# A change to a kernel

A Trainium2 kernel in raw Bass. Each change is traced through the code before it is run; then its result is given, and at the end why.

## The inputs

From the reference program:

~~~python
D_MODEL = 1024
BATCH = 1
SEQ = 256
DEPTH = 4
HEAD_DIM = 64
N_HEADS = D_MODEL // HEAD_DIM
D_FF = 2816
NORM_EPS = 1e-6
N_MIXERS = 3
REL_BUCKETS = 32
REL_MAX_DIST = 1024
QBLK = 128
A_KV_HEADS = 2
A_WINDOW = 128
B_KV_GROUPS = 4
CMP_LEN = 32
CMP_STRIDE = 16
CMP_HIDDEN = 256
SLC_BLK = 64
SLC_TOPK = 16
B_WINDOW = 512
B_QCHUNK = 128
MOBA_BLK = 256
MOBA_TOPK = 3
MOBA_QCHUNK = 64
NEG = -1e30
TINY = 1e-30
A_IN = N_HEADS * HEAD_DIM + 2 * A_KV_HEADS * HEAD_DIM
B_IN = N_HEADS * HEAD_DIM + 6 * B_KV_GROUPS * HEAD_DIM + 3 * N_HEADS
C_IN = 3 * N_HEADS * HEAD_DIM
N_A_LAYERS = (DEPTH + 2) // 3
N_B_LAYERS = (DEPTH + 1) // 3
N_C_LAYERS = DEPTH // 3
DEPTH_2 = 1
GRID_W = 64
N_Q_HEADS = 8
N_KV_HEADS = 2
GQA_GROUP = N_Q_HEADS // N_KV_HEADS
ATTN_W = N_Q_HEADS * HEAD_DIM
KV_W = N_KV_HEADS * HEAD_DIM
Q_BLOCK = 128
ROPE_THETA = 10000.0
SSD_HEAD_DIM = 64
SSD_HEADS = 8
SSD_W = SSD_HEADS * SSD_HEAD_DIM
SSD_GROUPS = 2
HEADS_PER_GROUP = SSD_HEADS // SSD_GROUPS
def setup_inputs(seed=0):
    out = dict(first_inputs(seed))
    for name, value in second_inputs(seed + 1).items():
        if name != "x":
            out[name + "_2"] = value
    return out
def setup_inputs(seed=0):
    import zlib
    import numpy as np
    out = dict(_drawn_inputs(seed))
    spreads = {}
    factors = {'norm_mix_w_2': 8.0,
     'b_gate_2': 8.0,
     'q_norm_w_2': 8.0,
     'k_norm_w_2': 8.0,
     'conv_b_2': 8.0,
     'dt_bias_2': 3.019,
     'd_skip_2': 81.421,
     'ssd_norm_w_2': 8.0,
     'norm_ffn_w_2': 7.272,
     'b_router_group_2': 8.0,
     'b_router_expert_2': 33.271}
    for name, (base, spread) in spreads.items():
        noise = np.random.default_rng([zlib.crc32(name.encode()), seed]).standard_normal(out[name].shape)
        drawn = base * np.exp(spread * noise) if base else spread * noise
        out[name] = __import__('jax').numpy.asarray(drawn.astype(out[name].dtype))
    for name, factor in factors.items():
        out[name] = (out[name] * factor).astype(out[name].dtype)
    return out
~~~

## The kernel

This version passes the check below. Parts that the changes do not touch are left out, as marked.

~~~python
from contextlib import ExitStack
import numpy as np
import concourse.bass as bass
from concourse import mybir
F32 = mybir.dt.float32
F32R = mybir.dt.float32r
I32 = mybir.dt.int32
ALU = mybir.AluOpType
ACT = mybir.ActivationFunctionType
AX = mybir.AxisListType.X
P = 128
SEQ = 256
NT = SEQ // P
D = 1024
KT = D // P
# ... lines 16 to 22 left out
EPS = 1e-6
# ... lines 24 to 26 left out
RING = 3
SLOT = 3 * KT * PAIR
# ... lines 29 to 53 left out
SLOTS = 5 * P
# ... lines 55 to 100 left out
def block_list(which=None):
    blocks = []
    for i in range(4):
        blocks.append(dict(kind="ffn", layer=i, sub=0))
        blocks.append(dict(kind="ABCA"[i], layer=i, j=i // 3))
        blocks.append(dict(kind="ffn", layer=i, sub=1))
    blocks.append(dict(kind="H"))
    blocks.append(dict(kind="moe"))
    return blocks if which is None else [blocks[i] for i in which]
def expert_units():
    slots, units = [], []
    big = iter(range(2 * 4))
    def slot(pos, j):
# ... lines 114 to 116 left out
        for T in tiles:
            units.append(dict(u=len(units), n=n, T=T, e=j // 2, first=j == 0, last=j == 7,
# ... lines 119 to 126 left out
        self.kind = kind
# ... lines 128 to 134 left out
class Semaphores:
    def __init__(self, nc, ctx):
        def some(names):
            return [ctx.enter_context(nc.semaphore(n)) for n in names.split()]
        self.raw0, self.raw1, self.raw2, self.slots_used = \
            some("raw0 raw1 raw2 slots_used")
        self.gain1, self.x_in, self.consts_in = \
            some("gain1 x_in consts_in")
        self.bias_rows_in, self.bias_tab, self.bias_ps, self.bias_sum, self.bias_rows_out, self.bias_in = \
            some("bias_rows_in bias_tab bias_ps bias_sum bias_rows_out bias_in")
# ... lines 145 to 152 stand in the diff
            some("x_tr hk_hi hk_lo r2_ps r2_bc")
        self.gu_hi, self.dn_hi, self.gu_lo, self.dn_lo, self.gu_done, self.silu = \
            some("gu_hi dn_hi gu_lo dn_lo gu_done silu")
        self.gate_cross, self.up_cross, self.gate_sum, self.up_sum = some("gate_cross up_cross gate_sum up_sum")
        self.gate_scaled, self.up_scaled, self.hid_done, self.hid_hi, self.hid_lo, self.down_done = \
            some("gate_scaled up_scaled hid_done hid_hi hid_lo down_done")
        self.proj, self.evac_act, self.evac_dve = \
            some("proj evac_act evac_dve")
        self.scores, self.sbias, self.smax, self.sexp, self.coef, self.psc = \
            some("scores sbias smax sexp coef psc")
        self.pT, self.pT_sb, self.oPV, self.oT_sb = \
            some("pT pT_sb oPV oT_sb")
        self.cmp_small, self.z2, self.gelu, self.chidT_ps = \
            some("cmp_small z2 gelu chidT_ps")
        self.chidT, self.kcb_ps, self.kcb, self.s_cmp, self.cmp_arg, self.cmp_exp = \
            some("chidT kcb_ps kcb s_cmp cmp_arg cmp_exp")
        self.pc, = some("pc")
        self.h_rows, self.h_small, self.h_sq, self.h_rope, self.h_qk_ps, self.h_qT = \
            some("h_rows h_small h_sq h_rope h_qk_ps h_qT")
        self.h_kT, self.h_ao, self.h_conv, self.h_silu, self.h_dtarg = \
            some("h_kT h_ao h_conv h_silu h_dtarg")
        self.h_dtexp, self.h_dta, self.h_acol_ps, self.h_cb_ps, self.h_xt_ps, self.h_row = \
            some("h_dtexp h_dta h_acol_ps h_cb_ps h_xt_ps h_row")
        self.h_acol, self.h_cb, self.h_xtok, self.h_rinv, self.h_ssdT = \
            some("h_acol h_cb h_xtok h_rinv h_ssdT")
        self.h_arg, self.h_exp, self.h_y, self.h_yss, self.h_yn, self.h_yT_ps = \
            some("h_arg h_exp h_y h_yss h_yn h_yT_ps")
        self.h_yT, self.h_so, self.h_merge2, self.h_mT_ps, self.h_mT_act, self.h_mT_dve, self.h_zs = \
            some("h_yT h_so h_merge2 h_mT_ps h_mT_act h_mT_dve h_zs")
        self.h_w_sum, self.h_bias_row = some("h_w_sum h_bias_row")
        self.e_small, self.e_lg, self.e_arg, self.e_exp, self.e_comb = \
            some("e_small e_lg e_arg e_exp e_comb")
        self.e_turn_act, self.e_turn_dve, self.e_x_hi, self.e_x_lo = \
            some("e_turn_act e_turn_dve e_x_hi e_x_lo")
        self.e_group, self.e_count, self.e_order, self.e_place, self.e_gather = \
            some("e_group e_count e_order e_place e_gather")
        self.e_h_hi, self.e_h_lo, self.e_weights_ps, self.e_weights, self.e_rows, self.e_back = \
            some("e_h_hi e_h_lo e_weights_ps e_weights e_rows e_back")
        self.e_gu_half, self.e_hid_tr, self.e_y_hi, self.e_y_lo = \
            some("e_gu_half e_hid_tr e_y_hi e_y_lo")
        self.chain_act, self.chain_dve, self.out_done = \
            some("chain_act chain_dve out_done")
class Program:
    def __init__(self, nc, ins, out, blocks, ctx):
        self.nc, self.ins, self.out, self.blocks = nc, ins, out, blocks
# ... lines 198 to 202 left out
    def number_fills(self):
        fill = 0
        for b in self.blocks:
            b["fill0"] = fill
            fill += {"ffn": NPAIR, "moe": NEXP * DEXP // PAIR, "A": 5, "B": 9, "C": 8, "H": 12}[b["kind"]]
    def map_memory(self):
# ... lines 209 to 222 left out
        self.xs = new("x_scaled", [P, NT, D])
# ... lines 224 to 230 left out
        self.gain = [new(f"gain{i}", [P, D]) for i in range(2)]
# ... lines 232 to 235 left out
        self.hT_hi, self.hT_lo = self.hT_both[:, :, 0, :], self.hT_both[:, :, 1, :]
        self.gu_hi = new("gu_hi", [P, 2, 2 * KT, P], F32R)
        self.gu_lo = new("gu_lo", [P, 2, 2 * KT, P], F32R)
        self.dn_hi = new("down_hi", [P, 2, D], F32R)
        self.dn_lo = new("down_lo", [P, 2, D], F32R)
        self.sg = new("silu_gate", [P, 2, SEQ])
        self.hid = new("hidden", [P, 2, SEQ])
# ... lines 243 to 326 left out
        spare = self.raw_at + 4 * SLOT * ((moe["fill0"] + 2) % RING if moe else 0)
# ... lines 328 to 358 left out
        self.st = new("stats", [P, 64])
# ... lines 360 to 367 left out
        self.psum = self.ctx.enter_context(nc.psum_tensor("psum_all", [P, 8, 512], F32))
        self.ident = self.cst[:, C_ID:C_ID + P]
# ... lines 370 to 376 left out
        self.sem = Semaphores(self.nc, self.ctx)
# ... lines 378 to 380 left out
        ins = self.ins
# ... lines 382 to 446 left out
    def mixer_layout(self, b):
        ins, kind = self.ins, b["kind"]
        loads, items = [], []
        def cols(w, *ranges):
# ... lines 451 to 503 left out
        elif kind == "C":
            w = ins["c_w_in"][0]
            vs, qs, ks = [], [], []
            vs.append(cols(w, (2 * D, 512)))
            for c in range(2):
                qs.append(cols(w, (512 * c, 512)))
                ks.append(cols(w, (D + 512 * c, 512)))
            vs.append(cols(w, (2 * D + 512, 512)))
# ... lines 512 to 524 left out
        else:
            w = ins["w_in_2"][0]
            c0 = H_QK + 128 + SSD_W
            f = cols(w, (c0, 4 * P))
            for t in range(4):
                T(f, t * P, None)
            f = cols(w, (c0 + 4 * P, 2 * P + 2 * SSD_H))
# ... lines 532 to 534 left out
            f = cols(w, (H_QK, 128 + SSD_W))
            N(f, 128, SSD_W, [self.z[:, a, :] for a in range(NT)], silu=True)
            N(f, 0, 128, [self.v[:, a, 0:128] for a in range(NT)])
            f = cols(w, (0, H_QK))
# ... lines 539 to 541 left out
            for g in range(4):
                f = cols(w, (c0 + 512 * g, 512))
# ... lines 544 to 555 left out
        sem = self.sem.chain_dve if name == "dve" else self.sem.chain_act
        ins.then_inc(sem, 1)
        engine.wait_ge(sem, self.chain[name])
    def plink(self, pool, ins):
        self.chain["pool"] += 1
        ins.then_inc(self.sem.mean_sq, 1)
        pool.wait_ge(self.sem.mean_sq, self.chain["pool"])
# ... lines 563 to 565 left out
def stream_weights(K, sp):
    ins = K.ins
    def wait_free(n):
        if n >= RING:
# ... lines 570 to 574 left out
            elif how == "y":
                sp.wait_ge(K.sem.y_done, 4 * (k + 1))
# ... lines 577 to 592 left out
    for b in K.blocks:
        n0 = b["fill0"]
        if b["kind"] == "ffn":
# ... lines 596 to 650 left out
def mixer_parts(K, load, slot):
    cuts = [(0, 3), (3, 6), (6, 8)]
    if load[0] == "cols":
# ... lines 654 to 661 left out
    view = slot[:, 0:nr * width].rearrange("p (r f) -> p r f", r=nr)
    src = w.rearrange("(r p) f -> p r f", p=P)
    third = [(0, nr // 3), (nr // 3, 2 * nr // 3), (2 * nr // 3, nr)]
    return [(view[:, a:b, :], src[:, r0 + a:r0 + b, :]) for a, b in third]
def store_x(K, sp):
# ... lines 667 to 673 stand in the diff
    return b is not None and b["kind"] == "ffn"
def x_order(b):
# ... lines 676 to 687 stand in the diff
    nc = K.nc
    n = ss.shape[1]
    v, y, t = (K.nt[:, i, 0:n] for i in range(3))
    def link(i):
        K.link(dve, "dve", i)
    link(nc.vector.tensor_scalar(v, ss, inv_n, EPS, ALU.mult, ALU.add))
# ... lines 694 to 702 left out
PRE_SS, PRE_V, PRE_R, POST_SS, POST_V, POST_R = 16, 20, 24, 32, 36, 40
def pool_pre(K, pool, b):
    nc, n, st = K.nc, b["n"], K.st
    v = st[:, PRE_V:PRE_V + NT]
    pool.wait_ge(K.sem.x_sq, 4 * (n + 1))
    K.plink(pool, nc.gpsimd.tensor_tensor(v, st[:, PRE_SS:PRE_SS + NT], st[:, PRE_SS + NT:PRE_SS + 2 * NT], ALU.add))
    K.plink(pool, nc.gpsimd.tensor_scalar(v, v, 1.0 / D, EPS, ALU.mult, ALU.add))
    nc.gpsimd.tensor_tensor(st[:, PRE_R:PRE_R + NT], v, K.minus_half.to_broadcast([P, NT]), ALU.pow)\
        .then_inc(K.sem.r_pre, NT)
def pool_post(K, pool, b):
    if not has_post(b):
        return
# ... lines 715 to 724 stand in the diff
def y_half(K, h, a):
    return K.psum[:, 2 * a + h, :]
def half(h):
    return slice(h * 512, (h + 1) * 512)
def act_x_square(K, act, b, h, a):
    wait_x(K, act, b, h, a)
    K.nc.scalar.activation(K.xs[:, a, half(h)], K.x[:, a, half(h)], ACT.Square,
                           accum_out=K.st[:, PRE_SS + NT * h + a:PRE_SS + NT * h + a + 1]).then_inc(K.sem.x_sq, 1)
# ... lines 733 to 764 stand in the diff
    K.nc.vector.scalar_tensor_tensor(out=K.hT_lo[:, k, :], in0=turned_k(K, k), scalar=g,
                                     in1=K.hT_hi[:, k, :].bitcast(F32), op0=ALU.mult, op1=ALU.subtract)\
        .then_inc(K.sem.hk_lo, 1)
def dve_into_folded(K, dve, prev, b):
    if prev is None:
        for k in range(4):
            dve_low_h(K, dve, b, k)
        dve_lo_gu(K, dve, 0, b["fill0"] % RING, b["tile0"] + 1)
        for k in range(4, KT):
# ... lines 774 to 790 stand in the diff
    f, T0, F0 = b["t"], b["tile0"], b["fill0"]
    def high(k):
        g = K.gcol[:, f * KT + k:f * KT + k + 1]
        act.wait_ge(K.sem.x_tr, KT * f + k + 1)
        K.nc.scalar.activation(K.hT_hi[:, k, :] if folds(b) else K.hT[:, k, :], turned_k(K, k), ACT.Copy, scale=g)\
            .then_inc(K.sem.hk_hi, 1)
    if prev is None:
        act.wait_ge(K.sem.gcol, 1)
        for k in range(4):
            high(k)
        for h, a in x_order(b):
            act_x_square(K, act, b, h, a)
        act_split_gu(K, act, 0, F0 % RING, 16 * (F0 + 1))
        for k in range(4, KT):
            high(k)
        act_split_gu(K, act, 1, F0 % RING, 16 * (F0 + 1))
        act_split_dn(K, act, 0, F0 % RING, 16 * (F0 + 1), None)
# ... lines 808 to 825 stand in the diff
        K.nc.tensor.matmul(K.psum[:, 7, SEQ:2 * SEQ], K.ident, K.cst[:, 0:SEQ], start=True, stop=True)
# ... lines 827 to 840 stand in the diff
        ins = K.nc.tensor.matmul(K.psum[:, 4, a * P:(a + 1) * P],
                                 K.st[:, PRE_R + a:PRE_R + a + 1].to_broadcast([P, P]), K.ident,
                                 start=True, stop=True)
    ins.then_inc(K.sem.r2_ps, 1)
def pool_gains(K, pool, b):
    n = b["n"]
# ... lines 847 to 853 stand in the diff
def raw_gu(K, slot, t):
    r = K.raw[:, slot, :] if isinstance(slot, int) else K.raw[:, bass.ds(slot, 1), :].rearrange("p a s -> p (a s)")
    return r[:, 0:2 * KT * PAIR].rearrange("p (k f) -> p k f", f=PAIR)[:, :, t * P:(t + 1) * P]
def raw_dn(K, slot, t):
    r = K.raw[:, slot, :] if isinstance(slot, int) else K.raw[:, bass.ds(slot, 1), :].rearrange("p a s -> p (a s)")
    o = 2 * KT * PAIR + t * D
    return r[:, o:o + D]
def act_split_gu(K, act, t, slot, landed):
    act.wait_ge(K.sem_raw[0], landed)
    act.wait_ge(K.sem_raw[1], landed)
    K.nc.scalar.activation(K.gu_hi[:, t, :, :], raw_gu(K, slot, t), ACT.Copy).then_inc(K.sem.gu_hi, 1)
# ... lines 865 to 869 left out
def dve_lo_gu(K, dve, t, slot, done):
    dve.wait_ge(K.sem.gu_hi, done)
    K.nc.vector.tensor_tensor(K.gu_lo[:, t, :, :], raw_gu(K, slot, t), K.gu_hi[:, t, :, :].bitcast(F32),
                              ALU.subtract).then_inc(K.sem.gu_lo, 1)
# ... lines 874 to 877 left out
def act_ffn(K, act, b):
    nc, T0, F0, n = K.nc, b["tile0"], b["fill0"], b["n"]
# ... lines 880 to 883 left out
    def silu(t, done, free, first=False):
        gate, up = (0, 2) if first else (4 + 2 * t, 5 + 2 * t)
# ... lines 886 to 891 left out
        nc.scalar.activation(K.sg[:, t, :], K.sg[:, t, :], ACT.Silu).then_inc(K.sem.silu, 1)
    s0, s1 = F0 % RING, (F0 + 1) % RING
    silu(0, T0 + 1, T0 if T0 else None, first=True)
# ... lines 895 to 914 left out
    after = K.blocks[n + 1] if n + 1 < len(K.blocks) else None
# ... lines 916 to 918 left out
    if folds(after):
# ... lines 920 to 923 left out
    if folds(after):
        split_gu(1, F1 % RING, 16 * (F1 + 1))
def dve_ffn(K, dve, b):
    nc, T0, F0 = K.nc, b["tile0"], b["fill0"]
# ... lines 928 to 931 left out
    def times_up(t, done, first=False):
        gate, up = (K.psum[:, 0, 0:SEQ], K.psum[:, 2, 0:SEQ]) if first else \
            (K.psum[:, 4 + 2 * t, 0:SEQ], K.psum[:, 5 + 2 * t, 0:SEQ])
        dve.wait_ge(K.sem.gate_cross, done)
        nc.vector.tensor_tensor(K.sg[:, t, :], gate, K.cross[:, 0, :], ALU.add).then_inc(K.sem.gate_sum, 1)
        dve.wait_ge(K.sem.gate_sum, done)
        nc.vector.tensor_tensor(K.sg[:, t, :], K.sg[:, t, :], K.r2_bc[:, :], ALU.mult).then_inc(K.sem.gate_scaled, 1)
# ... lines 939 to 944 left out
        nc.vector.tensor_tensor(K.hid[:, t, :], K.sg[:, t, :], K.us[:, t, :], ALU.mult).then_inc(K.sem.hid_done, 1)
    def lo_hid(t, done):
        dve.wait_ge(K.sem.hid_hi, done)
        nc.vector.tensor_tensor(K.hid_lo[:, t, :], K.hid[:, t, :], K.hid_hi[:, t, :].bitcast(F32),
# ... lines 949 to 951 left out
    times_up(0, T0 + 1, first=True)
# ... lines 953 to 969 left out
    after = K.blocks[b["n"] + 1] if b["n"] + 1 < len(K.blocks) else None
# ... lines 971 to 974 left out
    if folds(after):
# ... lines 976 to 978 left out
    if folds(after):
        lo_gu(1, F1 % RING, T1 + 2)
def pool_ffn(K, pool, b):
    nc, T0 = K.nc, b["tile0"]
    def high(t, done, dn_free):
        pool.wait_ge(K.sem.hid_done, done)
        if dn_free is not None:
            pool.wait_ge(K.sem.down_done, dn_free)
        nc.gpsimd.tensor_tensor(K.hid_hi[:, t, :], K.hid[:, t, :], K.one.to_broadcast([P, SEQ]), ALU.mult)\
            .then_inc(K.sem.hid_hi, 1)
    high(0, T0 + 1, None)
    high(1, T0 + 2, None)
    with pool.Fori(1, b["pairs"]) as i:
        t0, tm, t1, t2 = (pool.snap(i * 2 + (T0 + k)) for k in (0, -1, 1, 2))
        high(0, t1, tm)
        high(1, t2, t0)
def pe_ffn(K, pe, b):
    nc, T0, f = K.nc, b["tile0"], b["f"]
    def products(out, t, j, k):
        w_hi, w_lo = K.gu_hi[:, t, j, :], K.gu_lo[:, t, j, :]
        nc.tensor.matmul(out, w_hi, K.hT_both[:, k, :, :].rearrange("p c s -> p (c s)"), start=k == 0, stop=False)
        return nc.tensor.matmul(out[:, 0:SEQ], w_lo, K.hT_hi[:, k, :], start=False, stop=k == KT - 1)
    def first_tile():
# ... lines 1002 to 1012 stand in the diff
                ins = products(K.psum[:, 2 * part, :], 0, part * KT + k, k)
        ins.then_inc(K.sem.gu_done, 1)
    def gate_up(t, lo_done, bank_free, rstd=False):
        pe.wait_ge(K.sem.gu_lo, lo_done)
        if bank_free is not None:
            pe.wait_ge(K.sem.up_sum, bank_free)
# ... lines 1019 to 1025 stand in the diff
    def down(t, lo_done, first=False, last=False):
        pe.wait_ge(K.sem.dn_lo, lo_done)
        pe.wait_ge(K.sem.hid_lo, lo_done)
        for a in range(NT):
            h_hi, h_lo = (h[:, t, a * P:(a + 1) * P] for h in (K.hid_hi, K.hid_lo))
            for half in range(2):
                out = K.psum[:, 2 * a + half, :]
                d_hi, d_lo = (d[:, t, half * 512:(half + 1) * 512] for d in (K.dn_hi, K.dn_lo))
                nc.tensor.matmul(out, h_hi, d_hi, start=first, stop=False)
                nc.tensor.matmul(out, h_hi, d_lo, start=False, stop=False)
                ins = nc.tensor.matmul(out, h_lo, d_hi, start=False, stop=last)
                if last:
                    ins.then_inc(K.sem.y_done, 1)
# ... lines 1039 to 1041 left out
    gate_up(1, T0 + 2, None, rstd=True)
    down(0, T0 + 1, first=True)
# ... lines 1044 to 1052 left out
    pe.wait_ge(K.sem.y_done, 4 * (b["n"] + 1))
    pe.nop().then_inc(K.sem.down_done, 1)
def wait_evac(K, eng, b, q):
    it = b["items"][q]
    eng.wait_ge(K.sem.evac_act if it["by"] == "act" else K.sem.evac_dve, it["ev"])
def units_of(b):
# ... lines 1059 to 1063 left out
    for u, (a, quad, s) in enumerate(order):
        scored = s < 2
        units.append(dict(a=a, quad=quad, s=s, si=si if scored else None, q=u, u=u, stage=u // 8, first=True, last=True,
# ... lines 1067 to 1073 left out
def pe_mixer(K, pe, b):
# ... lines 1075 to 1085 left out
        it, bank = items[q], item_bank(q)
# ... lines 1087 to 1101 left out
    def scores(x):
# ... lines 1103 to 1106 left out
        for t in range(2):
            for half in range(2):
                hs = slice(half * HD, (half + 1) * HD)
# ... lines 1110 to 1114 left out
    def transposes(x):
# ... lines 1116 to 1118 left out
        if x["si"] is None:
            pe.wait_ge(K.sem.pc, NT)
            for r in range(4):
                ins = nc.tensor.transpose(K.psum[0:N_CMP, 4, r * P:(r + 1) * P],
                                          K.pc[:, x["a"], h0 + r, :], K.ident)
        else:
            pe.wait_ge(K.sem.psc, S0 + x["si"] + 1)
            for j in range(x["nk"] // P):
                for r in range(4):
                    ins = nc.tensor.transpose(K.psum[:, 4 + j, r * P:(r + 1) * P],
                                              K.SQ(x)[:, r, j * P:(j + 1) * P], K.ident)
# ... lines 1130 to 1137 left out
        bank, nj = 6 + u % 2, x["nk"] // P
        for half in range(2):
# ... lines 1140 to 1164 left out
        a, half = first_half[g]
# ... lines 1166 to 1171 left out
        ins = output(0, a, half)
        if g == 3:
            ins.then_inc(K.sem.slots_used, 1)
    keep_clock(K, KEEP_LAST)
    pe_turn_x(K, pe, b, 0)
    for k in range(KT):
        if k == 3:
            pe.wait_ge(K.sem.hk_hi, KT * turn + k + 1)
            pe_turn_x(K, pe, b, 1)
        pe.wait_ge(K.sem.hk_hi, KT * turn + k + 1)
# ... lines 1182 to 1207 left out
    for a in range(NT):
        for half in range(2):
            output(1, a, half).then_inc(K.sem.y_done, 1)
def dve_mixer(K, dve, b):
    nc, kind, units, items = K.nc, b["kind"], b["units"], b["items"]
# ... lines 1213 to 1215 left out
        it, bank = items[q], item_bank(q)
# ... lines 1217 to 1229 left out
                    ins = nc.vector.tensor_tensor(K.kT[to * HD:(to + 1) * HD, it["both"] + h, :],
                                                  K.psum[h * HD:(h + 1) * HD, bank, 0:SEQ],
                                                  K.r2_bc[h * HD:(h + 1) * HD, :], ALU.mult)
# ... lines 1233 to 1301 left out
    nc, kind, units, items = K.nc, b["kind"], b["units"], b["items"]
# ... lines 1303 to 1368 left out
def pool_compress_loads(K, pool, b):
    nc, ins = K.nc, K.ins
    if b["n"]:
        pool.wait_ge(K.sem.y_done, 4 * b["n"])
# ... lines 1373 to 1439 left out
def pe_compress(K, pe, b, step):
# ... lines 1441 to 1454 left out
    if step == 2:
        pe.wait_ge(K.sem.gelu, 1)
        for kv in range(2):
            for j in range(2):
                o = (2 * kv + j) * M
                ins = nc.tensor.transpose(K.psum[:, 2, o:o + M], K.chid[0:M, kv, j * P:(j + 1) * P],
                                          K.ident[0:M, 0:M])
# ... lines 1462 to 1464 left out
        for half in range(2):
# ... lines 1466 to 1474 left out
    if step == 4:
        pe.wait_ge(K.sem.kcb, 1)
        for a in range(NT):
            for h in range(NH):
                g, hs = h // (NH // G_B), slice((h % 2) * HD, (h % 2 + 1) * HD)
# ... lines 1480 to 1484 left out
def sp_hybrid_tables(K, sp, b):
    nc, ins = K.nc, K.ins
    if b["n"]:
        sp.wait_ge(K.sem.y_done, 4 * (b["n"] - 1))
# ... lines 1489 to 1493 left out
        sp.dma_start(K.cbias[:, :], ins["conv_b_2"][0].rearrange("(t p) -> p t", p=P)).then_inc(K.sem.h_small, 16)
    for dst, src in ((K.dtb[:, :], ins["dt_bias_2"]), (K.alog[:, :], ins["a_log_2"])):
        sp.dma_start(dst, src.rearrange("o r h -> o (r h)").to_broadcast([P, 2 * SSD_H])).then_inc(K.sem.h_small, 16)
    for dst, src, n in ((K.dskip[:, :], ins["d_skip_2"], SSD_H), (K.qkw[:, 0, :], ins["q_norm_w_2"], HD),
                        (K.qkw[:, 1, :], ins["k_norm_w_2"], HD), (K.ssdw[:, :], ins["ssd_norm_w_2"], SSD_W)):
# ... lines 1499 to 1505 stand in the diff
TRI = C_TRI - C_FIRST
HEAD_ITEMS = ((14, 15), (16,), (), (17,), (), (18,), (), (19,))
UNIT_ITEMS = ((20,), (21,), (22,), (23,), (), ())
def hybrid_bank(q):
    return (0, 2, 3, 1, 5)[q] if q < 5 else item_bank(q)
# ... lines 1511 to 1514 left out
def tri(K, way, jt, i0=0, i1=SEQ):
# ... lines 1516 to 1521 left out
def pe_hybrid(K, pe, b):
# ... lines 1523 to 1533 left out
        it, bank = items[q], hybrid_bank(q)
# ... lines 1535 to 1557 left out
    def state_products():
        pe.wait_ge(K.sem.h_silu, CONV_T)
        wait_evac(K, pe, b, 3)
        for jt in range(NT):
            for g in range(2):
                hs = slice(g * HD, (g + 1) * HD)
# ... lines 1564 to 1567 left out
        for a in range(NT):
            for t in range(4):
                ins = nc.tensor.transpose(K.psum[:, 6 + a, t * P:(t + 1) * P], K.xT[:, t, a * P:(a + 1) * P], K.ident)
# ... lines 1571 to 1602 left out
    def turn_qk():
# ... lines 1604 to 1606 left out
        for t in range(5):
            for a in range(NT):
                bank, o = (0, 0) if t == 4 else (4 + t // 2, t % 2 * SEQ)
                ins = nc.tensor.transpose(K.psum[:, bank, o + a * P:o + (a + 1) * P], K.qk[:, a, t * P:(t + 1) * P],
                                          K.ident)
        ins.then_inc(K.sem.h_qk_ps, 1)
    def scores(x):
# ... lines 1614 to 1618 left out
        for t in range(2):
            for half in range(2):
                hs = slice(half * HD, (half + 1) * HD)
# ... lines 1622 to 1625 left out
    def transposes(x):
# ... lines 1627 to 1630 left out
        for j in range(NT):
            for r in range(4):
                ins = nc.tensor.transpose(K.psum[:, 4 + j, r * P:(r + 1) * P],
                                          scores_of(K, x)[:, r, j * P:(j + 1) * P], K.ident)
# ... lines 1635 to 1643 left out
        for half in range(2):
# ... lines 1645 to 1663 left out
    def turn_merged(a):
        pe.wait_ge(K.sem.h_merge2, a + 1)
        for k in range(KT):
            ins = nc.tensor.transpose(K.psum[:, 4 + 2 * a + k // 4, k % 4 * P:(k % 4 + 1) * P],
                                      K.xs[:, a, k * P:(k + 1) * P], K.ident)
        ins.then_inc(K.sem.h_mT_ps, 1)
    def output(a, h):
# ... lines 1671 to 1675 left out
        ins.then_inc(K.sem.y_done, 1)
    keep_clock(K, KEEP_LAST)
    pe_turn_x(K, pe, b, 0)
    for k in range(KT):
        if k == 3:
            pe.wait_ge(K.sem.hk_hi, KT * turn + k + 1)
            pe_turn_x(K, pe, b, 1)
        pe.wait_ge(K.sem.hk_hi, KT * turn + k + 1)
# ... lines 1684 to 1736 left out
    pe.wait_ge(K.sem.y_done, 4 * (b["n"] + 1))
    pe.nop().then_inc(K.sem.slots_used, 1)
def dve_hybrid(K, dve, b):
# ... lines 1740 to 1916 left out
    for a in range(NT):
# ... lines 1918 to 1920 left out
        nc.vector.tensor_tensor(K.xs[:, a, :], K.xs[:, a, :], K.gates[:, a, D:], ALU.add).then_inc(K.sem.h_merge2, 1)
# ... lines 1922 to 1928 left out
def act_hybrid(K, act, b):
    nc, units, items = K.nc, b["units"], b["items"]
    U0, S0 = b["unit0"], b["sunit0"]
    def evacuate_tokens(q):
        it = items[q]
        act.wait_ge(K.sem.proj, b["item0"] + q + 1)
        nc.scalar.activation(it["dst"], K.psum[:, hybrid_bank(q), 0:it["n"]], ACT.Silu if it.get("silu") else ACT.Copy,
                             scale=K.st[:, PRE_R + it["a"]:PRE_R + it["a"] + 1]).then_inc(K.sem.evac_act, 1)
# ... lines 1937 to 1939 left out
    def decays(h):
        act.wait_ge(K.sem.h_arg, h + 1)
        for n, (way, jt, i0, i1) in enumerate(SSD_PARTS):
            part = K.dec[:, h % 2, n, i0:i1]
# ... lines 1944 to 1980 left out
    for h in range(SSD_H):
# ... lines 1982 to 1985 left out
        if h == 0:
# ... lines 1987 to 1989 left out
            for a in range(NT):
                nc.scalar.activation(K.xs[:, a, 0:H_QK], K.qk[:, a, :], ACT.Square).then_inc(K.sem.h_sq, 1)
# ... lines 1992 to 2006 left out
    for part in range(2):
# ... lines 2008 to 2023 left out
    nc, ins = K.nc, K.ins
# ... lines 2025 to 2049 left out
def pe_route(K, pe, b):
    nc = K.nc
    keep_clock(K, KEEP_LAST)
    for h in range(2):
        for a in range(NT):
            wait_x(K, pe, b, h, a)
            for k in range(4 * h, 4 * h + 4):
                ins = nc.tensor.transpose(turned_x(K, k)[:, a * P:(a + 1) * P], K.x[:, a, k * P:(k + 1) * P], K.ident)
                if a == 1:
                    ins.then_inc(K.sem.x_tr, 1)
# ... lines 2060 to 2078 left out
    for big in (True, False):
        for k in range(KT):
            if k >= 4:
                pe.wait_ge(K.sem.e_h_lo, k - 3 if big else k + 1)
            cols = slice(0, SEQ) if big else slice(SEQ, SLOTS)
# ... lines 2084 to 2088 left out
def act_route(K, act, b):
# ... lines 2090 to 2092 left out
    for k in range(4):
        act.wait_ge(K.sem.x_tr, KT * b["t"] + (k | 1) + 1)
# ... lines 2095 to 2107 left out
def dve_route(K, dve, b):
# ... lines 2109 to 2111 left out
    for k in range(4, KT):
        dve.wait_ge(K.sem.x_tr, KT * b["t"] + (k | 1) + 1)
# ... lines 2114 to 2136 left out
        ins = nc.vector.tensor_tensor(hot, tmp, wide(t1), ALU.is_equal)
# ... lines 2138 to 2203 left out
    nc.vector.tensor_copy(K.wt[:, :, 4], K.st[:, PRE_R:PRE_R + NT]).then_inc(K.sem.e_comb, 1)
# ... lines 2205 to 2211 left out
def act_hi_expert(K, act, b, n, t, free=None):
# ... lines 2213 to 2215 left out
    K.nc.scalar.activation(K.ge_hi[:, t, :, :, :].rearrange("p k g f -> p g k f"), raw_expert(K, b, n, t), ACT.Copy)\
        .then_inc(K.sem.gu_hi, 1)
def dve_lo_expert(K, dve, b, n, t):
    dve.wait_ge(K.sem.gu_hi, b["tile0"] + 2 * n + t + 1)
    K.nc.vector.tensor_tensor(K.ge_lo[:, t, :, :, :].rearrange("p k g f -> p g k f"), raw_expert(K, b, n, t),
                              K.ge_hi[:, t, :, :, :].rearrange("p k g f -> p g k f").bitcast(F32), ALU.subtract)\
        .then_inc(K.sem.gu_lo, 1)
def gate_up_bank(K, u):
    bank = K.psum[:, 6 + u % 2, :].rearrange("p (t g f) -> p t g f", t=2, g=2)
# ... lines 2225 to 2228 left out
    nc, T0, units, F0 = K.nc, b["tile0"], b["units"], b["fill0"]
# ... lines 2230 to 2273 left out
    nc, T0, units, F0 = K.nc, b["tile0"], b["units"], b["fill0"]
# ... lines 2275 to 2324 left out
def pe_experts(K, pe, b):
    nc, T0, units = K.nc, b["tile0"], b["units"]
# ... lines 2327 to 2331 left out
    def gate_up(x, t):
        u, n = x["u"], x["n"]
        pe.wait_ge(K.sem.gu_lo, T0 + 2 * n + t + 1)
# ... lines 2335 to 2337 left out
        for k in range(KT):
            h_hi, h_lo = tokens(x["T"], k)
            w_hi, w_lo = (w[:, t, k, :, :].rearrange("p g f -> p (g f)") for w in (K.ge_hi, K.ge_lo))
            nc.tensor.matmul(out, h_hi, w_hi, start=k == 0, stop=False)
            nc.tensor.matmul(out, h_hi, w_lo, start=False, stop=False)
            ins = nc.tensor.matmul(out, h_lo, w_hi, start=False, stop=k == KT - 1)
        ins.then_inc(K.sem.e_gu_half if t == 0 else K.sem.gu_done, 1)
    def turn(x):
        u = x["u"]
        pe.wait_ge(K.sem.hid_done, T0 + u + 1)
        for r in range(2):
            ins = nc.tensor.transpose(K.psum[:, 6 + u % 2, r * P:(r + 1) * P], K.hid[:, u % 2, r * P:(r + 1) * P], K.ident)
        ins.then_inc(K.sem.e_hid_tr, 1)
    def down(x):
# ... lines 2352 to 2354 left out
        if x["first"] and T > 2:
            pe.wait_ge(K.sem.e_y_lo, 2 * (order.index(T - 1) + 1))
        for r in range(2):
            h_hi, h_lo = (h[:, u % 2, r * P:(r + 1) * P] for h in (K.hid_hi, K.hid_lo))
            for h in range(2):
                out = K.psum[:, out_banks(T) + h, :]
                d_hi, d_lo = (d[:, r, half(h)] for d in (K.dn_hi, K.dn_lo))
                nc.tensor.matmul(out, h_hi, d_hi, start=x["first"] and r == 0, stop=False)
# ... lines 2363 to 2365 left out
    def scatter(T):
        pe.wait_ge(K.sem.e_y_lo, 2 * (order.index(max(T, 1)) + 1))
        for a in range(NT):
            for h in range(2):
# ... lines 2370 to 2373 left out
                if T == order[-1]:
                    ins.then_inc(K.sem.y_done, 1)
# ... lines 2376 to 2380 left out
    for x in units:
        u = x["u"]
        gate_up(x, 0)
        if u == 1:
# ... lines 2385 to 2391 left out
            for a in range(NT):
                ins = nc.tensor.matmul(K.psum[:, 4, a * P:(a + 1) * P], K.slot[:, a:a + 1].to_broadcast([P, P]), K.ident,
# ... lines 2394 to 2424 left out
def act_start(K, act):
    for i, row in enumerate(K.gain_rows):
        act.dma_start(K.gain[0][i * KT:(i + 1) * KT, 0:P], row.rearrange("(k p) -> k p", p=P))\
# ... lines 2428 to 2436 left out
def pe_start(K, pe):
# ... lines 2438 to 2440 left out
    K.nc.tensor.transpose(K.psum[:, 3, 0:rows], K.gain[0][0:rows, 0:P], K.ident[0:rows, 0:rows])\
# ... lines 2442 to 2466 left out
def build(nc, ins, out, blocks):
    ctx = ExitStack()
    with ctx:
        K = Program(nc, ins, out, blocks, ctx)
# ... lines 2471 to 2477 left out
        def _(act):
            act_start(K, act)
            for b in blocks:
                prev = blocks[b["n"] - 1] if b["n"] else None
                after = blocks[b["n"] + 1] if b["n"] + 1 < len(blocks) else None
                if folds(b):
                    act_into_turned(K, act, prev, b)
# ... lines 2485 to 2488 left out
                else:
                    act_into_turned(K, act, prev, b)
# ... lines 2491 to 2494 left out
                    for t in range(2 if folds(after) else 0):
                        act_split_gu(K, act, t, after["fill0"] % RING, 16 * (after["fill0"] + 1))
                act_y_squares(K, act, b)
        @block.vector
        def _(dve):
            dve_start(K, dve)
            for b in blocks:
                prev = blocks[b["n"] - 1] if b["n"] else None
                after = blocks[b["n"] + 1] if b["n"] + 1 < len(blocks) else None
                if folds(b):
# ... lines 2505 to 2525 stand in the diff
            for b in blocks:
                if b["kind"] == "moe":
                    pool_router_loads(K, pool, b)
                pool_pre(K, pool, b)
                pool_gains(K, pool, b)
# ... lines 2531 to 2544 left out
        def _(pe):
            pe_start(K, pe)
            for b in blocks:
# ... lines 2548 to 2577 left out
~~~

## The check

Each version is built for the chip and then run in the instruction-level simulator with its race detector on. The run must end, and the outputs must be finite and agree with the reference within bounds. A version can fail by a data race, a semaphore race, a deadlock, NaN or inf, wrong values, a read of memory that it has not written, or a refusal by the build. The simulator fills memory that was never written with NaN and refuses most reads of bytes that still belong to an earlier tile.

## Change 1, to the kernel above

~~~diff
--- before.py
+++ after.py
@@ -145,8 +145,8 @@
         self.bias_product, self.bias_turned, self.sinks_in = \
             some("bias_product bias_turned sinks_in")
         self.mean_sq, = some("mean_sq")
-        self.y_done, self.y_sq, self.r_post, self.y_scaled, self.x_new = \
-            some("y_done y_sq r_post y_scaled x_new")
+        self.y_done, self.y_sq, self.r_post, self.y_scaled, self.x_first, self.x_left, self.x_right, self.v_post = \
+            some("y_done y_sq r_post y_scaled x_first x_left x_right v_post")
         self.x_sq, self.r_pre = some("x_sq r_pre")
         self.gains_in, self.gains_ps, self.gcol = some("gains_in gains_ps gcol")
         self.x_tr, self.hk_hi, self.hk_lo, self.r2_ps, self.r2_bc = \
@@ -667,7 +667,7 @@
     out = K.out[0].rearrange("(a p) d -> p a d", p=P)
     for h, a in x_order(None):
         cols = slice(h * 512, (h + 1) * 512)
-        sp.wait_ge(K.sem.x_new, x_count(K, len(K.blocks), h, a))
+        sp.wait_ge(K.sem.x_right if h else K.sem.x_left, 2 * (len(K.blocks) - 1) + a + 1)
         sp.dma_start(out[:, a, cols], K.x[:, a, cols]).then_inc(K.sem.out_done, 16)
     sp.wait_ge(K.sem.out_done, 64)
 def folds(b):
@@ -676,12 +676,9 @@
     if b is not None:
         return [(h, a) for h in range(2) for a in range(NT)]
     return [(h, a) for a in range(NT) for h in range(2)]
-def x_count(K, n, h, a):
-    b = K.blocks[n] if n < len(K.blocks) else None
-    return 4 * (n - 1) + x_order(b).index((h, a)) + 1
 def wait_x(K, eng, b, h, a):
     if b["n"]:
-        eng.wait_ge(K.sem.x_new, x_count(K, b["n"], h, a))
+        eng.wait_ge(K.sem.x_right if h else K.sem.x_left, 2 * (b["n"] - 1) + a + 1)
     else:
         eng.wait_ge(K.sem.x_in, 16)
 def dve_rstd(K, dve, dst, ss, inv_n, factor=1.0):
@@ -715,10 +712,12 @@
     nc, st = K.nc, K.st
     for a in range(NT):
         v = st[:, POST_V + a:POST_V + a + 1]
+        pool.wait_ge(K.sem.y_sq, 4 * b["p"] + 2 * a + 1)
+        nc.gpsimd.tensor_scalar(v, st[:, POST_SS + 2 * a:POST_SS + 2 * a + 1], D * EPS, None, ALU.add)\
+            .then_inc(K.sem.v_post, 1)
+        pool.wait_ge(K.sem.v_post, NT * b["p"] + a + 1)
         pool.wait_ge(K.sem.y_sq, 4 * b["p"] + 2 * a + 2)
-        K.plink(pool, nc.gpsimd.tensor_tensor(v, st[:, POST_SS + 2 * a:POST_SS + 2 * a + 1],
-                                              st[:, POST_SS + 2 * a + 1:POST_SS + 2 * a + 2], ALU.add))
-        K.plink(pool, nc.gpsimd.tensor_scalar(v, v, 1.0 / D, EPS, ALU.mult, ALU.add))
+        K.plink(pool, nc.gpsimd.tensor_tensor(v, v, st[:, POST_SS + 2 * a + 1:POST_SS + 2 * a + 2], ALU.add))
         nc.gpsimd.tensor_tensor(st[:, POST_R + a:POST_R + a + 1], v, K.minus_half, ALU.pow).then_inc(K.sem.r_post, 1)
 def has_post(b):
     return b["kind"] not in ("H", "moe")
@@ -733,32 +732,68 @@
 def act_y_squares(K, act, b):
     if not has_post(b):
         return
+    spare = [area[:, :, :].rearrange("p t s -> p (t s)") for area in (K.sg, K.hid)]
     for a in range(NT):
         for h in range(2):
+            if 4 * b["p"] + 2 * a + h >= 2:
+                act.wait_ge(K.sem.y_sq, 4 * b["p"] + 2 * a + h - 1)
             act.wait_ge(K.sem.y_done, 4 * b["n"] + 2 * a + h + 1)
-            K.nc.scalar.activation(K.xs[:, a, half(h)], y_half(K, h, a), ACT.Square,
+            K.nc.scalar.activation(spare[h], y_half(K, h, a), ACT.Square,
                                    accum_out=K.st[:, POST_SS + 2 * a + h:POST_SS + 2 * a + h + 1])\
                 .then_inc(K.sem.y_sq, 1)
-def dve_scale_y(K, dve, b, h, a):
+def dve_gain_y(K, dve, b, h, a):
+    root_d = D ** 0.5
     dve.wait_ge(K.sem.gain1, 16 * (b["p"] + 1))
+    dve.wait_ge(K.sem.y_sq, 4 * b["p"] + 2 * a + h + 1)
+    K.nc.vector.scalar_tensor_tensor(out=K.xs[:, a, half(h)], in0=y_half(K, h, a),
+                                     scalar=root_d * (0.5 if b["kind"] == "ffn" else 1.0), in1=K.gain[1][:, half(h)],
+                                     op0=ALU.mult, op1=ALU.mult).then_inc(K.sem.y_scaled, 1)
+def dve_add_left(K, dve, b, a, first):
+    cols = slice(0, P) if first else slice(P, 512)
+    x = K.x[:, a, cols]
+    dve.wait_ge(K.sem.y_scaled, 4 * b["p"] + 2 * a + 1)
     dve.wait_ge(K.sem.r_post, NT * b["p"] + a + 1)
-    K.nc.vector.scalar_tensor_tensor(out=K.xs[:, a, half(h)], in0=y_half(K, h, a),
-                                     scalar=K.st[:, POST_R + a:POST_R + a + 1], in1=K.gain[1][:, half(h)],
-                                     op0=ALU.mult, op1=ALU.mult).then_inc(K.sem.y_scaled, 1)
-def dve_add_y(K, dve, b, h, a):
+    K.nc.vector.scalar_tensor_tensor(out=x, in0=K.xs[:, a, cols], scalar=K.st[:, POST_R + a:POST_R + a + 1],
+                                     in1=x, op0=ALU.mult, op1=ALU.add)\
+        .then_inc(K.sem.x_first if first else K.sem.x_left, 1)
+def dve_add_right(K, dve, b, a):
+    x = K.x[:, a, half(1)]
+    dve.wait_ge(K.sem.y_scaled, 4 * b["p"] + 2 * a + 2)
+    dve.wait_ge(K.sem.r_post, NT * b["p"] + a + 1)
+    K.nc.vector.scalar_tensor_tensor(out=x, in0=K.xs[:, a, half(1)], scalar=K.st[:, POST_R + a:POST_R + a + 1],
+                                     in1=x, op0=ALU.mult, op1=ALU.add).then_inc(K.sem.x_right, 1)
+def dve_add_plain(K, dve, b, h, a):
     x = K.x[:, a, half(h)]
-    if has_post(b):
-        after = K.blocks[b["n"] + 1]
-        dve.wait_ge(K.sem.y_scaled, 4 * b["p"] + x_order(after).index((h, a)) + 1)
-        K.nc.vector.scalar_tensor_tensor(out=x, in0=K.xs[:, a, half(h)], scalar=0.5 if b["kind"] == "ffn" else 1.0,
-                                         in1=x, op0=ALU.mult, op1=ALU.add).then_inc(K.sem.x_new, 1)
+    dve.wait_ge(K.sem.y_done, 4 * b["n"] + 2 * a + h + 1)
+    K.nc.vector.tensor_tensor(x, x, y_half(K, h, a), ALU.add).then_inc(K.sem.x_right if h else K.sem.x_left, 1)
+def dve_update_most(K, dve, prev):
+    if prev["kind"] == "ffn":
+        dve_gain_y(K, dve, prev, 0, 0)
+        dve_gain_y(K, dve, prev, 1, 0)
+        dve_gain_y(K, dve, prev, 0, 1)
+        dve_gain_y(K, dve, prev, 1, 1)
+        dve_add_left(K, dve, prev, 0, True)
+        dve_add_left(K, dve, prev, 1, True)
+        dve_add_left(K, dve, prev, 0, False)
+        dve_add_left(K, dve, prev, 1, False)
     else:
-        dve.wait_ge(K.sem.y_done, 4 * b["n"] + 2 * a + h + 1)
-        K.nc.vector.tensor_tensor(x, x, y_half(K, h, a), ALU.add).then_inc(K.sem.x_new, 1)
-def dve_update(K, dve, b, h, a):
-    if has_post(b):
-        dve_scale_y(K, dve, b, h, a)
-    dve_add_y(K, dve, b, h, a)
+        dve_gain_y(K, dve, prev, 0, 0)
+        dve_gain_y(K, dve, prev, 1, 0)
+        dve_add_left(K, dve, prev, 0, True)
+        dve_add_left(K, dve, prev, 0, False)
+        dve_add_right(K, dve, prev, 0)
+        dve_gain_y(K, dve, prev, 0, 1)
+        dve_gain_y(K, dve, prev, 1, 1)
+        dve_add_left(K, dve, prev, 1, True)
+        dve_add_left(K, dve, prev, 1, False)
+def dve_update(K, dve, prev, b):
+    if has_post(prev):
+        dve_update_most(K, dve, prev)
+        for a in range(0 if prev["kind"] == "ffn" else 1, NT):
+            dve_add_right(K, dve, prev, a)
+    else:
+        for h, a in x_order(b):
+            dve_add_plain(K, dve, prev, h, a)
 def dve_low_h(K, dve, b, k):
     g = K.gcol[:, b["t"] * KT + k:b["t"] * KT + k + 1]
     dve.wait_ge(K.sem.hk_hi, KT * b["t"] + k + 1)
@@ -774,17 +809,14 @@
             dve_low_h(K, dve, b, k)
         dve_lo_gu(K, dve, 1, b["fill0"] % RING, b["tile0"] + 2)
     else:
-        dve_update(K, dve, prev, 0, 0)
-        dve_update(K, dve, prev, 0, 1)
-        dve_scale_y(K, dve, prev, 1, 0)
+        dve_update_most(K, dve, prev)
         dve_low_h(K, dve, b, 0)
         dve_low_h(K, dve, b, 1)
-        dve_add_y(K, dve, prev, 1, 0)
-        dve_low_h(K, dve, b, 2)
-        dve_scale_y(K, dve, prev, 1, 1)
-        dve_low_h(K, dve, b, 3)
-        dve_add_y(K, dve, prev, 1, 1)
-        for k in range(4, KT):
+        if prev["kind"] == "ffn":
+            dve_add_right(K, dve, prev, 0)
+            dve_low_h(K, dve, b, 2)
+        dve_add_right(K, dve, prev, 1)
+        for k in range(3 if prev["kind"] == "ffn" else 2, KT):
             dve_low_h(K, dve, b, k)
     dve_lo_dn(K, dve, 0, b["fill0"] % RING, b["tile0"] + 1)
 def act_into_turned(K, act, prev, b):
@@ -808,18 +840,22 @@
     else:
         if folds(b):
             act_split_dn(K, act, 0, F0 % RING, 16 * (F0 + 1), T0 - 1 if folds(prev) else None)
-        act_x_square(K, act, b, 0, 0)
         for k in range(4):
             high(k)
+        act_x_square(K, act, b, 0, 0)
         act_x_square(K, act, b, 0, 1)
         act_x_square(K, act, b, 1, 0)
-        for k in range(4, KT):
-            high(k)
+        high(4)
+        high(5)
         act_x_square(K, act, b, 1, 1)
+        high(6)
+        high(7)
     act.wait_ge(K.sem.r2_ps, f + 1)
     K.nc.scalar.activation(K.r2_bc[:, :], K.psum[:, 4, 0:SEQ], ACT.Copy).then_inc(K.sem.r2_bc, 1)
 def turned_k(K, k):
-    return K.psum[:, 4 + k % 4, (k // 4) * SEQ:(k // 4 + 1) * SEQ]
+    if k < 4:
+        return K.psum[:, 4 + k, 0:SEQ]
+    return K.psum[:, 1 if k < 6 else 3, k % 2 * SEQ:(k % 2 + 1) * SEQ]
 KEEP_LAST, KEEP_TURN, KEEP_MIX = 5, 1, 17
 def keep_clock(K, count):
     for _ in range(count):
@@ -827,14 +863,18 @@
 def pe_turn_x(K, pe, b, h):
     if b["n"] == 0:
         pe.wait_ge(K.sem.consts_in, 16)
-    for a in range(NT):
-        if h == 0 and a == 1 and b["n"]:
-            keep_clock(K, KEEP_TURN)
-        wait_x(K, pe, b, h, a)
-        for k in range(4 * h, 4 * h + 4):
-            ins = K.nc.tensor.transpose(turned_k(K, k)[:, a * P:(a + 1) * P], K.x[:, a, k * P:(k + 1) * P], K.ident)
-            if a == 1:
-                ins.then_inc(K.sem.x_tr, 1)
+    if h == 1:
+        wait_x(K, pe, b, 1, 1)
+    for k0, k1 in ((0, 1), (1, 4)) if h == 0 and b["n"] else ((4 * h, 4 * h + 4),):
+        for a in range(NT):
+            if k0 == 0 and k1 == 1:
+                pe.wait_ge(K.sem.x_first, 2 * (b["p"] - 1) + a + 1)
+            else:
+                wait_x(K, pe, b, h, a)
+            for k in range(k0, k1):
+                ins = K.nc.tensor.transpose(turned_k(K, k)[:, a * P:(a + 1) * P], K.x[:, a, k * P:(k + 1) * P], K.ident)
+                if a == 1:
+                    ins.then_inc(K.sem.x_tr, 1)
 def pe_rstd_rows(K, pe, b):
     pe.wait_ge(K.sem.r_pre, NT * (b["n"] + 1))
     for a in range(NT):
@@ -847,7 +887,8 @@
     nc = K.nc
     if has_post(b):
         if n:
-            pool.wait_ge(K.sem.x_new, 4 * n)
+            pool.wait_ge(K.sem.x_left, 2 * n)
+            pool.wait_ge(K.sem.x_right, 2 * n)
         else:
             pool.wait_ge(K.sem.gcol, 1)
         nc.gpsimd.dma_start(K.gain[1][:, :], b["post_gain"].to_broadcast([P, D])).then_inc(K.sem.gain1, 16)
@@ -1002,11 +1043,18 @@
         if b["n"]:
             keep_clock(K, KEEP_LAST)
         pe_turn_x(K, pe, b, 0)
-        for k in range(KT):
-            if k == 0:
-                pe.wait_ge(K.sem.gu_lo, T0 + 1)
+        pe.wait_ge(K.sem.gu_lo, T0 + 1)
+        pe.wait_ge(K.sem.hk_hi, KT * b["t"] + 1)
+        for part in range(2):
+            out, w_hi, w_lo = K.psum[:, 2 * part, :], K.gu_hi[:, 0, part * KT, :], K.gu_lo[:, 0, part * KT, :]
+            nc.tensor.matmul(out[:, 0:SEQ], w_hi, K.hT_hi[:, 0, :], start=True, stop=False)
+            nc.tensor.matmul(out[:, 0:SEQ], w_lo, K.hT_hi[:, 0, :], start=False, stop=False)
+        pe.wait_ge(K.sem.hk_lo, KT * f + 1)
+        for part in range(2):
+            nc.tensor.matmul(K.psum[:, 2 * part, SEQ:], K.gu_hi[:, 0, part * KT, :], K.hT_lo[:, 0, :],
+                             start=False, stop=False)
+        for k in range(1, KT):
             if k == 3:
-                pe.wait_ge(K.sem.hk_lo, KT * f + k + 1)
                 pe_turn_x(K, pe, b, 1)
             pe.wait_ge(K.sem.hk_lo, KT * f + k + 1)
             for part in range(2):
@@ -1019,7 +1067,7 @@
         for part in range(2):
             out = K.psum[:, 4 + 2 * t + part, :]
             for k in range(KT):
-                if rstd and part == 0 and k == 4:
+                if rstd and part == 0 and k == 2:
                     pe_rstd_rows(K, pe, b)
                 ins = products(out, t, part * KT + k, k)
         ins.then_inc(K.sem.gu_done, 1)
@@ -1499,7 +1547,8 @@
         sp.dma_start(dst, src.to_broadcast([P, n])).then_inc(K.sem.h_small, 16)
 def pool_gate_bias(K, pool, b):
     if b["n"]:
-        pool.wait_ge(K.sem.x_new, 4 * b["n"])
+        pool.wait_ge(K.sem.x_left, 2 * b["n"])
+        pool.wait_ge(K.sem.x_right, 2 * b["n"])
     K.nc.gpsimd.dma_start(K.bgrow[:, :], K.ins["b_gate_2"][0:1, :]).then_inc(K.sem.h_bias_row, 16)
 H_SMALL = 16 * (CONV_T + 1 + 2 + 4)
 SSD_PARTS = ((0, 0, 0, SEQ), (1, 0, 0, P), (0, 1, P, SEQ), (1, 1, 0, SEQ))
@@ -2505,21 +2554,18 @@
                     dve_into_folded(K, dve, prev, b)
                     dve_ffn(K, dve, b)
                 elif b["kind"] == "moe":
-                    for h, a in x_order(b):
-                        dve_update(K, dve, prev, h, a)
+                    dve_update(K, dve, prev, b)
                     dve_route(K, dve, b)
                     dve_experts(K, dve, b)
                 else:
-                    for h, a in x_order(b):
-                        dve_update(K, dve, prev, h, a)
+                    dve_update(K, dve, prev, b)
                     if b["kind"] == "H":
                         dve_hybrid(K, dve, b)
                     else:
                         dve_mixer(K, dve, b)
                     for t in range(2 if folds(after) else 0):
                         dve_lo_gu(K, dve, t, after["fill0"] % RING, after["tile0"] + t + 1)
-            for h, a in x_order(None):
-                dve_update(K, dve, blocks[-1], h, a)
+            dve_update(K, dve, blocks[-1], None)
         @block.gpsimd
         def _(pool):
             pool.wait_ge(K.sem.consts_in, 16)
~~~

### Trace

1. The hunks in order.
 - Semaphores: `x_new` goes; `x_first`, `x_left`, `x_right`, `v_post` come.
 - `store_x`, `wait_x`: counts become `2 * (n - 1) + a + 1` per half.
 - `pool_post`: D*EPS is added to the first sum, then the second sum is added.
 - `act_y_squares`: the dump moves from `xs` to `sg` and `hid`.
 - DVE update: gain times y into `xs` first, then `xs * r + x` in column pieces.
 - `dve_into_folded`, `act_into_turned`: new order.
 - `turned_k`: k = 4, 5 go to bank 1 and k = 6, 7 to bank 3; k = 0..3 keep banks 4..7, columns 0:256.
 - `pe_turn_x`: k = 0 waits on `x_first`; h = 1 waits on `x_right` for a = 1.
 - `pool_gains`, `pool_gate_bias`: two waits replace one.
 - `first_tile`: k = 0 is split and the k == 3 `hk_lo` wait before the turn goes. `pe_rstd_rows` moves to k == 2.
 - `build`: `dve_update` takes both blocks.

2. Counts of x. Each block's update gives `x_left` two increments (a = 0, 1) and `x_right` two. For b n=1, a=0 the wait is 1 and a=1 is 2; for n=5, a=1 it is 10. `store_x` uses the last block in the same way. A block with post also gives `x_first` two. For n=1, p=1 in the leading run, PE waits 1 and 2. Counts agree. A left half is complete at `x_left` only if its first 128 columns are too; those were issued earlier on DVE, whose queue the Trainium skill gives as strict FIFO.

3. Does the pool arithmetic keep the value? v = ss0 + D*EPS + ss1, to the power -0.5, equals 1/sqrt(D) times the rstd. `root_d = D ** 0.5` restores it, and the factor 0.5 for ffn moved along. `v_post` reaches 2p + a + 1 by one increment per a, so the second instruction sees v. The value is unchanged.

4. Square dumps. With i = 4p + 2a + h, the wait is `y_sq >= i - 1` from i = 2. At i=2 that is 1, so square 0 into the same spare is complete; at i=3 it is 2. Both writes to one spare are ordered. In ffn the last reader of `sg` and `hid` feeds the final down products, which precede `y_done`. What mixers keep at those bytes is in lines left out.

5. DVE reads y banks after `y_sq >= 4p + 2a + h + 1`, so ACT has finished with the bank first. `gain1` is waited as before. `dve_add_left` waits `y_scaled` 4p + 2a + 1. In the ffn order (0,0), (1,0), (0,1), (1,1) the increments are 1, 2, 3, 4, which matches; the other order also gives 1, 2 and 3, 4. Closed by these counts.

6. Are banks 0..3 free when PE writes again? Banks 0 and 2 are overwritten by `first_tile` after the h = 0 turn, hence after `x_first` 2, which in the ffn order follows all four `dve_gain_y`; in the mixer order it follows them as well. Banks 1 and 3 are overwritten by the h = 1 turn after `wait_x(K, pe, b, 1, 1)`, so after both right updates. The reads of y are closed.

7. Split k = 0 in `first_tile`. The first matmul has start=True on columns 0:256 of bank 0 and clears the bits of the bank; the Trainium skill ("PSUM — Partial Sum Buffer") says a matmul without the flag overwrites where the bit is clear. The later `SEQ:` product therefore overwrites, then k = 1 adds. Both parts get the three products of `products`. `hk_hi` at 8t + 1 and `hk_lo` at 8f + 1 cover the operands. No wrong sum.

8. Order of waits. PE turns k 0..3 without needing ACT squares; ACT does `high` 0..3 before any square; DVE low 0 and 1 need only those. The h = 1 turn comes after `hk_lo` for k = 1, 2. DVE does low 2 after right 0 in the ffn case, and right updates depend on nothing of PE's new block beyond its h = 0 turn. No cycle appears.

9. The turned banks. Question: can anything touch bank 1 while PE still writes k = 5 there? For h = 1 PE runs a = 0 over k = 4..7, then a = 1 over k = 4..7, with an increment on each a = 1 transpose. The transpose k=4, a=1 writes bank 1 columns 128:256 and raises `x_tr` to 8t + 5. The next PE instruction, k=5, a=1, writes bank 1 columns 384:512.

10. ACT's `high(4)` has `act.wait_ge(K.sem.x_tr, KT * f + k + 1)`, which is 8t + 5, and reads `turned_k(K, 4)`, bank 1 columns 0:256. That wait passes before k=5, a=1 has completed. No line orders this read with that write. Before the change k = 4 was in bank 4 and k = 5 in bank 5, so the same wait kept them apart. The same occurs for k = 6 and 7 in bank 3: wait 8t + 7 against the write that gives 8t + 8. The byte ranges are disjoint, but the banks and all quadrants are the same. The Trainium skill states that a TensorE write and a ScalarE read in one bank and quadrant at once collide, disjoint columns included. Could an earlier wait delay ACT enough? `act_x_square(K, act, b, 1, 0)` before `high(4)` needs only `x_right`, not any transpose of the h = 1 turn. For n = 0 a split stands before, which gives no wait on `x_tr` either. By contrast `act_route` and `dve_route` wait `(k | 1) + 1`, the count that lets a pair complete.

11. DVE against ACT in the same bank. `dve_low_h(4)` waits `hk_hi` 8t + 5 and reads bank 1; ACT next runs `high(5)` on bank 1 with only `x_tr` 8t + 6. In an ffn block nothing orders the two; the skill counts read against read of two engines as a collision too. Bank 3 has the pair low 6 and high 7.

12. Remaining: `pe_rstd_rows` at k == 2 writes bank 4 after all `hk_lo` waits of `first_tile`, so `turned_k(0)` is consumed. In mixers, whether projections already hold bank 1 or 3 at k == 3 rests on left-out lines.

13. Forecast: arithmetic and counts hold, and no wait cycle shows. The pair packing of k = 4..7 leaves PE's k=5 write and ACT's `high(4)` in bank 1 unordered, already in the first block, as well as DVE's low 4 beside ACT's `high(5)`. A PSUM bank conflict reported as a data race is the likely first failure.

Verdict before the run: it fails with a data race (chance of passing: 13 in 100).

### Result

The version failed with a data race.

~~~text
PsumBankConflict: PSUM bank conflict (core 0): Activation READ(psum_all) and the earlier PE WRITE(psum_all) both use PSUM bank 1, partitions 0-31, and nothing orders them: the earlier instruction is PE instruction #30 and engine Activation is only synchronized with PE instructions through #29.
Prior Instruction I-8677 :  PE Matmult out=[dt.float32@psum_all_set+896:[[4096, 128], [1, 128]]] in=[dt.float32@consts_sb_152_set:[[318, 128], [1, 128]], dt.float32@x_res_49_set+1664:[[2048, 128], [1, 128]]] start_tensor_calc=True stop_tensor_calc=True is_transpose=True tile_size=(128, 128) tile_position=(0, 0)  update:S[x_tr]++1
Current Instruction I-1619 : ACT Activation wait:S[x_tr]>=5 out=[dt.float32r@hT_both_59_set+2048:[[4096, 128], [1, 256]]] in=[dt.float32@psum_all_set+512:[[4096, 128], [1, 256]], 0, dt.float32@gain_cols_156_set+4:[[112, 128], [1, 1]], 0] func=ActivationFunctionType.Copy  update:S[hk_hi]++1
~~~

## Trying a fix

Step 10 found it: PE #30 writes `psum_all`+896, bank 1 columns 384:512, while `high(4)`, waiting `x_tr` >= 5, covers PE only through #29. `turned_k` pairs the tiles, so ACT must wait for the pair; step 11's DVE read needs the same cure.

~~~diff
--- before.py
+++ after.py
@@ -797,5 +797,5 @@
 def dve_low_h(K, dve, b, k):
     g = K.gcol[:, b["t"] * KT + k:b["t"] * KT + k + 1]
-    dve.wait_ge(K.sem.hk_hi, KT * b["t"] + k + 1)
+    dve.wait_ge(K.sem.hk_hi, KT * b["t"] + (k if k < 4 else k | 1) + 1)
     K.nc.vector.scalar_tensor_tensor(out=K.hT_lo[:, k, :], in0=turned_k(K, k), scalar=g,
                                      in1=K.hT_hi[:, k, :].bitcast(F32), op0=ALU.mult, op1=ALU.subtract)\
@@ -824,5 +824,5 @@
     def high(k):
         g = K.gcol[:, f * KT + k:f * KT + k + 1]
-        act.wait_ge(K.sem.x_tr, KT * f + k + 1)
+        act.wait_ge(K.sem.x_tr, KT * f + (k if k < 4 else k | 1) + 1)
         K.nc.scalar.activation(K.hT_hi[:, k, :] if folds(b) else K.hT[:, k, :], turned_k(K, k), ACT.Copy, scale=g)\
             .then_inc(K.sem.hk_hi, 1)
~~~

For k = 4, 5 the counts become 6 and for 6, 7 they become 8, so PE finishes a bank before ACT reads it, and ACT before DVE does. PE raises all four counts in one turn and ACT never waits for these low parts, so no cycle arises. The hidden risk is a left-out mixer line that uses bank 1 or 3 early, or data under the new dumps in `sg` and `hid`. Chance of passing: 71 in 100.

The patched version passed the check.

The run confirms that the two waits together satisfy the check; the patched version was not run on a chip, and the DVE hunk was not tested alone. The patch cures the fault and gives up only overlap inside a pair. One clause of the text before that run is false: "ACT never waits for these low parts". ACT's `r2_ps` wait follows `first_tile`'s `hk_lo` waits, but it stands after `high(7)`, so no cycle arises.

## Why change 1 failed

The deciding rule, given by the message and the page "PSUM — Partial Sum Buffer" of the Trainium skill, is that exclusion between engines goes by bank and quadrant, not by byte. In the original kernel k = 4 to 7 lay in banks 4 to 7, one to a bank, so a count per tile was enough.

A chip would be exposed too: the skill page reports `PSUM_COLLISION` and wrong read data, disjoint columns included. This version on a chip: not run.

The trace in hindsight. The forecast was right, by the real cause; steps 9 and 10 decided it. Step 11's second fault, DVE low 4 beside ACT `high(5)`, follows from the code and the skill page but is not named by the message; the patch closes it together with the first, and no run showed it alone. Steps 4 and 12 left open what rested on left-out mixer lines; the patched version's pass shows that the checker finds no conflict in the `sg` and `hid` dumps or in the mixers' use of banks 1 and 3.

To carry over. When a change packs PSUM tiles with separate per-tile semaphore counts into one bank, compare each consumer's wait with the producer's other writes to that bank, and each pair of readers on different engines, by bank and quadrant rather than by columns.
